# A change to a kernel

A Trainium2 kernel in Tile. Each change is traced through the code before it is run; then its result is given, and at the end why.

## The inputs

From the reference program:

~~~python
D_MODEL = 1024
BATCH = 1
SEQ = 512
DEPTH = 2
N_MIXERS = 2
RMS_EPS = 1e-6
GM_CHUNK = 128
GM_WIDTH = 2 * D_MODEL
GM_GROUPS = 8
GM_GROUP_DIM = GM_WIDTH // GM_GROUPS
RET_QK_DIM = 256
RET_HEADS = D_MODEL // RET_QK_DIM
RET_V_DIM = 2 * D_MODEL // RET_HEADS
RET_CHUNK = 128
ROPE_BASE = 10000.0
D_FF = 4 * D_MODEL
N_A = (DEPTH + 1) // 2
N_B = DEPTH // 2
kernel_name = "hybrid_gmlp_retention_trunk"
_drawn_inputs = setup_inputs
def setup_inputs(seed: int = 0) -> dict:
    key = jax.random.key(seed)
    ks = jax.random.split(key, 16)
    f32 = jnp.float32
    nrm = lambda k, shape, scale: jax.random.normal(k, shape, f32) * scale
    return {
        "x": nrm(ks[0], (BATCH, SEQ, D_MODEL), 1.0),
        "norm_mix_g": 1.0 + nrm(ks[1], (DEPTH, D_MODEL), 0.02),
        "norm_ffn_g": 1.0 + nrm(ks[2], (DEPTH, D_MODEL), 0.02),
        "a_w_in": nrm(ks[3], (N_A, D_MODEL, 2 * GM_WIDTH), D_MODEL ** -0.5),
        "a_b_in": nrm(ks[4], (N_A, 2 * GM_WIDTH), 0.02),
        "a_v_norm_g": 1.0 + nrm(ks[5], (N_A, GM_WIDTH), 0.02),
        "a_w_s": nrm(ks[6], (N_A, GM_GROUPS, GM_CHUNK, GM_CHUNK), GM_CHUNK ** -0.5),
        "a_b_s": 1.0 + nrm(ks[7], (N_A, GM_GROUPS, GM_CHUNK), 0.02),
        "a_w_out": nrm(ks[8], (N_A, GM_WIDTH, D_MODEL), GM_WIDTH ** -0.5),
        "b_w_in": nrm(ks[9], (N_B, D_MODEL, 2 * RET_HEADS * (RET_QK_DIM + RET_V_DIM)), D_MODEL ** -0.5),
        "b_head_norm_g": 1.0 + nrm(ks[10], (N_B, RET_HEADS * RET_V_DIM), 0.02),
        "b_w_out": nrm(ks[11], (N_B, RET_HEADS * RET_V_DIM, D_MODEL), (RET_HEADS * RET_V_DIM) ** -0.5),
        "mlp_w1": nrm(ks[12], (DEPTH, D_MODEL, D_FF), D_MODEL ** -0.5),
        "mlp_w2": nrm(ks[13], (DEPTH, D_FF, D_MODEL), D_FF ** -0.5),
        "final_norm_g": 1.0 + nrm(ks[14], (D_MODEL,), 0.02),
    }
def setup_inputs(seed=0):
    import zlib
    import numpy as np
    out = dict(_drawn_inputs(seed))
    spreads = {}
    factors = {'a_b_in': 2.947,
     'a_v_norm_g': 16.573,
     'a_b_s': 18.127,
     'b_head_norm_g': 147.601,
     'final_norm_g': 23.462,
     'norm_ffn_g': 4.578}
    for name, (base, spread) in spreads.items():
        noise = np.random.default_rng([zlib.crc32(name.encode()), seed]).standard_normal(out[name].shape)
        drawn = base * np.exp(spread * noise) if base else spread * noise
        out[name] = __import__('jax').numpy.asarray(drawn.astype(out[name].dtype))
    for name, factor in factors.items():
        out[name] = (out[name] * factor).astype(out[name].dtype)
    return out
~~~

## The kernel

This version passes the check below. Parts that the changes do not touch are left out, as marked.

~~~python
from contextlib import ExitStack
import numpy as np
import concourse.bass as bass
import concourse.tile as tile
from concourse import mybir
from concourse.masks import make_identity
from concourse._compat import with_exitstack
F32 = mybir.dt.float32
F32R = mybir.dt.float32r
I32 = mybir.dt.int32
AF = mybir.ActivationFunctionType
ALU = mybir.AluOpType
PSUM = bass.MemoryType.PSUM
P = 128
T = 512
D = 1024
KD = D // P
NT = T // P
FF = 4096
GW = 2048
H = 4
DK = 256
DV = 512
EPS = 1e-6
class Raw:
    def __init__(self, src, parts=1, adds=(), over=None):
        self.src, self.parts, self.tile, self.done = src, parts, None, 0
        self.adds, self.over, self.next, self.slot, self.split, self.uses = adds, over, None, None, 0, 0
        if over is not None:
            over.next = self
    def free(self):
        return self.split >= self.uses and (self.next is None or self.next.free())
class Piece:
    def __init__(self, raw, view, shape, raws=(), make=None, over=None):
        self.raws, self.view, self.shape = [raw, *raws], view, shape
        self.make, self.over = make, over
        self.src = self.hi = self.lo = None
def pieces_f(w, rows, cols):
    out = []
    for c in range(cols[0], cols[1], 256):
        raw = Raw(w[rows[0] : rows[1], c : c + 256].rearrange("(k p) n -> p k n", p=P))
        for i in range(2):
            out.append(Piece(raw, (slice(None), slice(None), slice(i * P, (i + 1) * P)), [P, 8, P]))
    return out
def pieces_t(w, rows, cols, parts=1):
    out = []
    for r in range(rows[0], rows[1], 512):
        raw = Raw(w[r : r + 512, cols[0] : cols[1]].rearrange("(k p) n -> p k n", p=P), parts)
        for i in range(2):
            out.append(Piece(raw, (slice(None), slice(2 * i, 2 * i + 2), slice(None)), [P, 2, 512]))
    return out
def pieces_o(w, rows, cols):
    out = []
    for c in range(cols[0], cols[1], 512):
        raw = Raw(w[rows[0] : rows[1], c : c + 512].rearrange("(k p) n -> p k n", p=P))
        for i in range(2):
            out.append(Piece(raw, (slice(None), slice(None), slice(i * 256, (i + 1) * 256)), [P, 4, 256]))
    return out
@with_exitstack
def trunk(ctx, tc, x, norm_mix_g, norm_ffn_g, a_w_in, a_b_in, a_v_norm_g, a_w_s, a_b_s, a_w_out,
# ... lines 61 to 63 left out
    keep = ctx.enter_context(tc.tile_pool(name="keep", bufs=1))
    wts = ctx.enter_context(tc.tile_pool(name="wts", bufs=3))
    bigp = ctx.enter_context(tc.tile_pool(name="bigp", bufs=17))
    work = ctx.enter_context(tc.tile_pool(name="work", bufs=2))
    psum = ctx.enter_context(tc.tile_pool(name="psum", bufs=6, space=PSUM))
    LOOK = 3
    extra = []
    def big(shape, dt, name):
        return bigp.tile(shape, dt, tag="big", name=name)
    def tmp(name, tag, bufs=2):
        return work.tile([P, T], F32, tag=tag, name=name, bufs=bufs)
    def zt(name):
        return tmp(name, "z", 4)
    def acc(name):
        return psum.tile([P, 512], F32, tag="acc", name=name, bufs=6)
    def mis(name):
        return psum.tile([P, 512], F32, tag="mis", name=name, bufs=2)
    def f32(ap):
        return ap.bitcast(F32)
    ident = keep.tile([P, P], F32, name="ident")
    onesr = keep.tile([P, P], F32R, name="onesr")
    rows = keep.tile([P, P], F32, name="rows")
    rows2 = keep.tile([16, P], F32, name="rows2")
    gT = keep.tile([P, 80], F32, name="gT")
    wide = keep.tile([P, D], F32, name="wide")
    rbc, r2bc = wide[:, 0:T], wide[:, T:D]
    r4 = keep.tile([P, NT], F32, name="r4")
    rh4 = keep.tile([P, NT], F32, name="rh4")
    ssqv = keep.tile([P, NT, 4], F32, name="ssqv")
    rs4 = keep.tile([P, NT], F32, name="rs4")
    ssf = keep.tile([P, NT, 2], F32, name="ssf")
    ms0 = keep.tile([P, NT], F32, name="ms0")
    mhalf = keep.tile([P, NT], F32, name="mhalf")
    keep.tile([P, 336], F32, name="fill")
# ... lines 98 to 112 left out
    nc.scalar.copy(out=onesr, in_=rows)
    MIX, FFN, VG, HG, BU = 0, 16, 32, 48, 64
    order, steps, raws, pending = [], [], [], []
    pos = {"raw": 0, "piece": 0, "low": 0, "done": 0}
    def load_part(r):
        s = r.src.shape[1] // r.parts
        i = r.done
        nc.sync.dma_start(out=r.tile[:, i * s : (i + 1) * s, :], in_=r.src[:, i * s : (i + 1) * s, :])
        r.done += 1
    def place(r):
# ... lines 123 to 126 left out
        if used.count("own") < 2:
            r.slot = "own"
            return wts.tile(shape, F32, tag="raw", name=name, bufs=2)
# ... lines 130 to 151 left out
    def prep_tiles(i):
        p = order[i]
        p.hi = wts.tile(p.shape, F32R, tag="wH", name=f"wH{i}", bufs=4)
        p.lo = wts.tile(p.shape, F32R, tag="wL", name=f"wL{i}", bufs=3)
    def prep(upto, low=None):
        low = upto if low is None else low
        while pos["piece"] < min(upto, len(order)):
            p = order[pos["piece"]]
            if p.over is not None:
                lower(order.index(p.over) + 1)
            while any(raws.index(r) >= pos["raw"] for r in p.raws):
                load_raws()
                if any(raws.index(r) >= pos["raw"] for r in p.raws):
                    lower(pos["low"] + 1)
            prep_tiles(pos["piece"])
            p.src = p.make() if p.make else p.raws[0].tile[p.view]
            nc.scalar.copy(out=p.hi, in_=p.src)
            pos["piece"] += 1
        lower(low)
    def lower(low):
        while pos["low"] < min(low, len(order)):
            p = order[pos["low"]]
            nc.vector.tensor_sub(out=p.lo, in0=p.src, in1=f32(p.hi))
            for r in p.raws:
                r.split += 1
            pos["low"] += 1
            load_raws()
    def launch(g):
        if next(g, "end") != "end":
            pending.append(g)
    def advance():
        for g in list(pending):
            if next(g, "end") == "end":
                pending.remove(g)
    def flush():
        while pending:
            advance()
    def refill():
        n = pos["done"]
        prep(n + (LOOK if n >= 4 else 1), n + (LOOK - 1 if n >= 4 else 1))
    def step(fn, *ps):
        for p in ps:
            order.append(p)
            raws.extend(r for r in p.raws if r not in raws)
            for r in p.raws:
                r.uses += 1
        steps.append((fn, ps))
    def do(fn):
        step(lambda: fn())
    def mm3(ps, ah, al, bh, bl, start, stop, resumed=False):
        for i, (a, b) in enumerate(((ah, bh), (ah, bl), (al, bh))):
            nc.tensor.matmul(ps, lhsT=a, rhs=b, start=start and i == 0, stop=stop and i == 2, skip_group_check=resumed)
    state = {}
    def norm_chunk(k, gcol):
        norm_split(k, gcol)
        squares(k, gcol)
    def fresh_h(k):
        if k % 4 == 0:
            for h, n in ((hH, "hH"), (hL, "hL")):
                t = big([P, 4, T], F32R, f"{n}{k}")
                h[k : k + 4] = [t[:, i, :] for i in range(4)]
    def norm_split(k, gcol):
        fresh_h(k)
        g = gT[:, gcol + k : gcol + k + 1]
        nc.vector.tensor_scalar_mul(hH[k], xT[k], g)
        nc.vector.scalar_tensor_tensor(out=hL[k], in0=xT[k], scalar=g, in1=f32(hH[k]), op0=ALU.mult, op1=ALU.subtract)
    def squares(k, gcol):
        if k == 0:
            state["ssq"] = tmp(f"ssq{gcol}", "ssq", 1)
            nc.scalar.activation(state["ssq"], xT[k], AF.Square)
        else:
            sq = tmp(f"sq{gcol}_{k}", "sq")
            nc.scalar.activation(sq, xT[k], AF.Square)
            nc.gpsimd.tensor_tensor(out=state["ssq"], in0=state["ssq"], in1=sq, op=ALU.add)
    def rsqrt(dst, a, n):
        nc.gpsimd.tensor_tensor(out=dst, in0=a, in1=mhalf[:, 0:n], op=ALU.pow)
    def over_tokens(v):
        return v.unsqueeze(2).broadcast_to([P, NT, P])
    def by_token(v):
        return v.rearrange("p (n j) -> p n j", j=P)
    diag_mask = ident.unsqueeze(1).broadcast_to([P, NT, P])
    def split(src, name, low=nc.vector):
        tag = "uz" if src.shape[1] == T else "small"
        hi, lo = [work.tile(list(src.shape), F32R, tag=tag, name=f"{name}_{i}", bufs=2) for i in range(2)]
        nc.scalar.copy(out=hi, in_=src)
        low.tensor_tensor(out=lo, in0=src, in1=f32(hi), op=ALU.subtract)
        return hi, lo
    def stats(ssq, dst, scale, name):
        hi, lo = split(ssq, f"st_{name}", nc.gpsimd)
        yield
        ps = mis(f"st_{name}")
        nc.tensor.matmul(ps, lhsT=onesr, rhs=hi, start=True, stop=False)
        nc.tensor.matmul(ps, lhsT=onesr, rhs=lo, start=False, stop=True)
        own = tmp(f"own_{name}", "uz")
        a = work.tile([P, NT], F32, tag="ms", name=f"ms_{name}", bufs=2)
        nc.vector.tensor_tensor(out=by_token(own), in0=by_token(ps), in1=diag_mask, op=ALU.mult)
        nc.vector.tensor_reduce(out=a, in_=by_token(own), op=ALU.add, axis=mybir.AxisListType.X)
        nc.vector.tensor_scalar(out=a, in0=a, scalar1=scale, scalar2=EPS, op0=ALU.mult, op1=ALU.add)
        rsqrt(dst, a, NT)
        yield
    def spread(src, dst, name):
        d = []
        for part in split(src, f"sp_{name}"):
            dg = work.tile([P, T], F32R, tag="uz", name=f"dg{len(d)}_{name}", bufs=2)
            nc.vector.tensor_tensor(out=by_token(dg), in0=diag_mask, in1=over_tokens(f32(part)), op=ALU.mult)
            d.append(dg)
        yield
        ps = mis(f"bc_{name}")
        nc.tensor.matmul(ps, lhsT=onesr, rhs=d[0], start=True, stop=False)
        nc.tensor.matmul(ps, lhsT=onesr, rhs=d[1], start=False, stop=True)
        nc.scalar.copy(out=dst, in_=ps)
    def norm(name, wide=True, square=False):
        yield from stats(state["ssq"], r4, 1.0 / D, name)
        if wide:
            yield from spread(r4, rbc, name)
            if square:
                nc.scalar.activation(r2bc, rbc, AF.Square)
    def mm_f(p, ps, bH, bL, ks, last):
        for k in ks:
            mm3(ps, p.hi[:, k, :], p.lo[:, k, :], bH[k], bL[k], k == 0, k == last)
    def mm_o(p, t, ps, bH, bL):
        ts = slice(t * P, (t + 1) * P)
        for k in range(4):
            mm3(ps, p.hi[:, k, ts], p.lo[:, k, ts], bH[:, k, :], bL[:, k, :], k == 0, k == 3)
    def feat(p, bufs, evac, name, behind=None, bank=acc):
        def run(p):
            ps = bank(name)
            mm_f(p, ps, *bufs(), range(8), 7)
            advance()
            refill()
            if behind:
                behind()
            launch(evac(ps))
        step(run, p)
    def feat_late(p, q, bufs, evacs, name, cut, behind=None):
        def run(p, q):
            pa, pb = acc(f"{name}a"), acc(f"{name}b")
            flush()
            for ks in (range(cut), range(cut, 8)):
                for r, ps in ((p, pa), (q, pb)):
                    mm_f(r, ps, *bufs(), ks, 7)
            advance()
            refill()
            if behind:
                behind()
            launch(evacs[0](pa))
            launch(evacs[1](pb))
        step(run, p, q)
    def tokens(plist, bufs, evac, name, behind=None, last=None, banks=(acc,) * 4):
        accs = {}
        behind = behind or {}
        def one(i):
            def run(p):
                if i == 0:
                    for n in range(NT):
                        accs[n] = banks[n](f"{name}_{n}")
                aH, aL = bufs()
                for n in range(NT):
                    s = slice(n * P, (n + 1) * P)
                    for k in range(2):
                        kk = 2 * i + k
                        mm3(accs[n], aH[kk][:, s], aL[kk][:, s], p.hi[:, k, :], p.lo[:, k, :], kk == 0, kk == 7)
                advance()
                refill()
                if i in behind:
                    behind[i]()
                if i == 3:
                    for n in range(NT):
                        launch(evac(n, accs[n]))
            return run
        for i, p in enumerate(plist[:2] if last else plist):
            step(one(i), p)
        if last:
            step(lambda *ps: last(bufs, accs, evac, *ps), *plist[2:])
    def hs():
        return hH, hL
    win = a_w_in[0]
# ... lines 329 to 331 left out
    def load_x(b, h=None):
        s = slice(0, 256) if h is None else slice(h * P, (h + 1) * P)
        nc.sync.dma_start(out=xr2[b // 2][:, b % 2, :, s], in_=xb[:, :, b * 256 + s.start : b * 256 + s.stop])
    def load_a():
        bx["v"] = big([P, GW], F32, "bvb")
        nc.sync.dma_start(out=bx["v"], in_=a_b_in[0, GW : 2 * GW].partition_broadcast(P))
        bx["ws"] = big([P, 2, 8, P], F32, "ws")
        nc.sync.dma_start(out=bx["ws"][:, 0], in_=a_w_s[0].rearrange("g t s -> t g s"))
    def columns(src, lo, hi):
        n = hi - lo
        ps = mis(f"g_t{lo}")
        nc.tensor.transpose(ps[:, 0:n], src[0:n, :], ident[0:n, 0:n])
        nc.vector.tensor_copy(gT[:, lo:hi], ps[:, 0:n])
    def x_chunk(k, first=None):
        ps = (mis, acc)[k // 2 % 2](f"xt{k}")
        for n in range(NT):
# ... lines 348 to 359 left out
    def ws_prep():
        w = bx["ws"]
        for i in range(2):
            ps = mis(f"wst{i}")
            for g in range(4):
                nc.tensor.transpose(ps[:, g * P : (g + 1) * P], w[:, 0, 4 * i + g, :], ident)
            nc.scalar.copy(out=w[:, 1, 4 * i : 4 * i + 4, :], in_=ps.rearrange("p (g t) -> p g t", t=P))
        nc.gpsimd.affine_select(out=w[:, 1], in_=w[:, 1], pattern=[[0, 8], [1, P]], compare_op=ALU.is_ge, fill=0.0, base=0, channel_multiplier=-1)
        bsh = bx["bs"] = w[:, 0]
        nc.sync.dma_start(out=bsh, in_=a_b_s[0].partition_broadcast(P))
    def evac_v(j):
        def ev(n, ps):
            if n == 0:
                v_raw[j] = big([P, NT, 512], F32, f"v{j}")
            z, v = zt(f"vz{j}_{n}"), v_raw[j][:, n, :]
            nc.vector.scalar_tensor_tensor(out=z, in0=ps, scalar=r4[:, n : n + 1], in1=bx["v"][:, j * 512 : (j + 1) * 512], op0=ALU.mult, op1=ALU.add)
            nc.scalar.activation(v, z, AF.Gelu_apprx_tanh)
            nc.scalar.activation(z, v, AF.Square, accum_out=ssqv[:, n, j : j + 1])
            return iter(())
        return ev
    def v_stats():
        s = work.tile([P, NT], F32, tag="ms", name="ssv", bufs=2)
        a = work.tile([P, NT], F32, tag="ms2", name="msv", bufs=1)
        nc.vector.tensor_reduce(out=s, in_=ssqv, op=ALU.add, axis=mybir.AxisListType.X)
        nc.vector.tensor_scalar(out=a, in0=s, scalar1=1.0 / GW, scalar2=EPS, op0=ALU.mult, op1=ALU.add)
        rsqrt(rs4, a, NT)
        v_scale(0)
    def v_scale(j):
        for n in range(NT):
            v = v_raw[j][:, n, :]
            nc.scalar.activation(v, v, AF.Copy, scale=rs4[:, n : n + 1])
    def evac_u(f):
        def ev(ps):
            j, c = f // 4, f % 4
            if c == 0:
                gu[j] = big([P, 4, T], F32, f"gu{j}")
            z = zt(f"uz{f}")
            nc.vector.tensor_mul(z, ps, rbc)
            nc.scalar.activation(gu[j][:, c, :], z, AF.Gelu_apprx_tanh, bias=gT[:, BU + f : BU + f + 1])
            return iter(())
        return ev
    def gate(f):
        j, c, g = f // 4, f % 4, f // 2
        ps = mis(f"sg{f}")
# ... lines 404 to 423 left out
        launch(gen())
    def evac_x(gcol=None, scaled=False):
        def ev(i, ps):
            if scaled:
                t = tmp(f"xs{i}", "uz")
                nc.vector.tensor_mul(t, ps, r2bc)
                nc.vector.tensor_add(xT[i], xT[i], t)
            else:
                nc.vector.tensor_add(xT[i], xT[i], ps)
            if gcol is not None:
                norm_chunk(i, gcol)
        return ev
    def out_piece(p, i, h, name, gcol=None, between=None, behind=None, act=None, bank=acc, scaled=False):
        ev = evac_x(gcol, scaled)
        hi, lo = act or (yH, yL)
        def run(p):
            for t in range(2):
                ps = bank(f"{name}{h}_{i}{t}")
                mm_o(p, t, ps, hi[h], lo[h])
                if t == 1:
                    advance()
                    refill()
                    if behind:
                        behind()
                elif between:
                    between()
                ev(2 * i + t, ps)
        step(run, p)
    def nxt(g, times=1):
        return lambda: [next(g, None) for _ in range(times)]
    nrm = norm("mix0")
    vl = [pieces_t(win, (0, D), (GW + 512 * j, GW + 512 * (j + 1)), parts=4 if j == 0 else 1) for j in range(4)]
    accs0 = {}
    def two_chunks(i):
        prep(i + 2)
        for k in (2 * i + 2, 2 * i + 3):
            x_chunk(k)
        for k in (2 * i, 2 * i + 1):
            squares(k, MIX)
    def first_chunk(k):
        p = order[0]
        x_chunk(k, [lambda: nc.scalar.copy(out=p.hi[:, k, :], in_=p.raws[0].tile[:, k, :]),
                    lambda: nc.vector.tensor_sub(out=p.lo[:, k, :], in0=p.raws[0].tile[:, k, :], in1=f32(p.hi[:, k, :]))])
    def v0(i):
        def run(p):
            if i == 0:
                for n in range(NT):
                    accs0[n] = acc(f"v0_{n}")
            if i in (1, 2):
                two_chunks(i)
            for k in range(2):
                kk = 2 * i + k
                if i == 0 and k == 1:
                    two_chunks(0)
                if i == 3:
                    prep(5 + k)
                    if k == 0:
                        squares(6, MIX)
                        squares(7, MIX)
                    else:
                        next(nrm)
                wh, wl = p.hi[:, k, :], p.lo[:, k, :]
                for j, (h, w) in enumerate(((hH, wh), (hH, wl), (hL, wh))):
                    if kk == 0 and j == 1:
                        first_chunk(1)
                    for n in range(NT):
                        nc.tensor.matmul(accs0[n], lhsT=h[kk][:, n * P : (n + 1) * P], rhs=w, start=kk == 0 and j == 0, stop=kk == 7 and j == 2)
                if i == 2 and k == 0:
                    columns(rows, 16, 80)
            if i == 3:
                next(nrm)
                for n in range(NT):
                    launch(evac_v(0)(n, accs0[n]))
                next(nrm)
        return run
    for i, p in enumerate(vl[0]):
        step(v0(i), p)
    tokens(vl[1], hs, evac_v(1), "v1", banks=(acc, acc, mis, mis))
    tokens(vl[2], hs, evac_v(2), "v2", {0: nxt(nrm), 1: ws_prep})
    tokens(vl[3], hs, evac_v(3), "v3")
    ul = [pieces_f(win, (0, D), (512 * j, 512 * (j + 1))) for j in range(4)]
    ol = [pieces_o(a_w_out[0], (512 * j, 512 * (j + 1)), (0, D)) for j in range(4)]
    def U(j, i, f=None):
        feat(ul[j][i], hs, evac_u(4 * j + i), f"u{j}_{i}", (lambda: gate(f)) if f is not None else None)
    def O(j, i, f=None):
        out_piece(ol[j][i], i, j, "o", FFN if j == 3 else None, behind=(lambda: gate(f)) if f is not None else None)
    do(advance)
    U(0, 0)
# ... lines 512 to 535 left out
    for i in range(4):
        O(2, i, 13 + i if i < 3 else None)
    do(flush)
    for i in range(4):
        O(3, i)
    aH, aL, aF, tok = {}, {}, {}, {}
    def evac_n(l, q, i):
        def ev(ps):
# ... lines 544 to 547 left out
            if ("rbc", l) in state:
                r = zt(f"r{i}")
                nc.vector.scalar_tensor_tensor(out=r, in0=ps, scalar=0.0, in1=rbc, op0=ALU.max, op1=ALU.mult)
                nc.scalar.activation(a, r, AF.Square)
                return
            nc.scalar.activation(a, ps, AF.Relu)
            while ("rbc", l) not in state:
                yield
            nc.vector.tensor_mul(a, a, rbc)
# ... lines 557 to 559 left out
    def split_a(l, i):
        b = 6 + i // 4
        if i % 4 == 0:
            aH[b] = big([P, 4, T], F32R, f"aH{l}_{i}")
            aL[b] = big([P, 4, T], F32R, f"aL{l}_{i}")
        h, lo, a = aH[b][:, i % 4, :], aL[b][:, i % 4, :], aF[b][:, i % 4, :]
        nc.scalar.copy(out=h, in_=a)
        nc.vector.tensor_sub(out=lo, in0=a, in1=f32(h))
    def last_acts():
        return tuple([d[j][:, c, :] for j in (6, 7) for c in range(4)] for d in (aH, aL))
    def seven(w, row, col, a, dst, name, plan=range(7), behind={}):
        def part(i, j):
            r, c = row + 512 * i, col + 512 * j
            return w[r : r + 512, c : c + 512].rearrange("(k p) n -> p k n", p=P)
        t1 = Raw(part(0, 0), adds=[part(0, 1)])
        t2 = Raw(part(1, 1), adds=[part(1, 1)], over=t1)
        t4 = Raw(part(1, 0), adds=[part(1, 0)], over=t2)
        wraws = [Raw(part(0, 0)), t1, Raw(part(1, 0)), t2, Raw(part(1, 1)), Raw(part(0, 1), adds=[part(1, 1)]), t4]
        pl = [[Piece(r, (slice(None), slice(2 * i, 2 * i + 2), slice(None)), [P, 2, 512]) for i in range(2)] for r in wraws]
        parts, banks = {}, {}
        BANK = "acbacaa"
        FIRST = (0, 1, 2)
        OUT = [((0, 0), ALU.add), ((1, 1), ALU.add), ((0, 0), ALU.add), ((0, 1), ALU.subtract), ((0, 1), ALU.add), ((1, 1), ALU.subtract), ((1, 0), ALU.add)]
        def one(s, i):
            then = dict(zip(plan, plan[1:])).get(s)
            def run(p):
                bk = BANK[s]
                if i == 0 and s in FIRST:
                    banks[bk] = [acc(f"sm{name}{bk}{t}") for t in range(2)]
                for t in range(2):
                    for k in range(2):
                        kk = 2 * i + k
                        mm3(banks[bk][t], *parts[s](kk, t), p.hi[:, k, :], p.lo[:, k, :], s in FIRST and kk == 0, kk == 3, True)
                advance()
                refill()
                if i == 0 and then is not None:
                    parts[then] = a(then)
                if (s, i) in behind:
                    behind[s, i]()
                if i == 1:
                    (m, n), op = OUT[s]
                    for t in range(2):
                        v = dst[n][:, 2 * m + t, :]
                        if (n, m) in fresh:
                            nc.scalar.activation(v, banks[bk][t], AF.Copy, scale=1.0 if op == ALU.add else -1.0)
                        else:
                            nc.vector.tensor_tensor(out=v, in0=v, in1=banks[bk][t], op=op)
                    fresh.discard((n, m))
            return run
        def begin():
            parts[plan[0]] = a(plan[0])
        return t1, begin, [lambda s=s: [step(one(s, i), pl[s][i]) for i in range(2)] for s in plan]
    lo_t, hi_t = slice(0, T // 2), slice(T // 2, T)
    def half(v):
        return v.rearrange("p (k t) -> p k t", t=T // 2)
    def side_split(sp):
        return lambda k, t: tuple(sp[:, j, k, t * P : (t + 1) * P] for j in range(2))
    def side_acts(b, name):
        sums = {}
        def block(h, ts, c):
            return aF[b + h][:, 2 * c : 2 * c + 2, ts]
        def src(s, c):
            if s in (0, 2, 6):
                return block(*((0, lo_t), None, (1, lo_t), None, None, None, (1, hi_t))[s], c)
            if s == 1:
                sums["s", c] = half(tmp(f"sa{name}{c}", "uz"))
                nc.vector.tensor_sub(out=sums["s", c], in0=block(0, hi_t, c), in1=block(1, hi_t, c))
            elif s == 3:
                nc.vector.tensor_sub(out=sums["s", c], in0=sums["s", c], in1=block(0, lo_t, c))
            elif s == 4:
                nc.vector.tensor_add(out=sums["s", c], in0=sums["s", c], in1=block(1, lo_t, c))
            else:
                sums["d", c] = half(tmp(f"sd{name}{c}", "sq"))
                nc.vector.tensor_sub(out=sums["d", c], in0=block(0, lo_t, c), in1=block(0, hi_t, c))
                return sums["d", c]
            return sums["s", c]
        def make(s):
            sp = big([P, 2, 4, T // 2], F32R, f"sp{name}{s}")
            for c in range(2):
                v = src(s, c)
                hi, lo = sp[:, 0, 2 * c : 2 * c + 2, :], sp[:, 1, 2 * c : 2 * c + 2, :]
                nc.scalar.copy(out=hi, in_=v)
                nc.vector.tensor_sub(out=lo, in0=v, in1=f32(hi))
            return side_split(sp)
        return make
    def side_h(gcol, name):
        sums = {}
        def g(k):
            return gT[:, gcol + k : gcol + k + 1]
        def scaled(c, k0, ts):
            t = half(sums["all"][:, 2 + c, :])
            for i in range(2):
                k = k0 + 2 * c + i
                nc.scalar.activation(t[:, i, :], xT[k][:, ts], AF.Copy, scale=g(k))
            return t
        def combine(out, c, k0, ts, t):
            for i in range(2):
                k = k0 + 2 * c + i
                nc.vector.scalar_tensor_tensor(out=out[:, i, :], in0=xT[k][:, ts], scalar=g(k), in1=t[:, i, :], op0=ALU.mult, op1=ALU.subtract)
        def make(s):
            if s in (0, 2, 6):
                k0, t0 = ((0, 0), None, (4, 0), None, None, None, (4, 2))[s]
                return lambda k, t: tuple(v[k0 + k][:, (t0 + t) * P : (t0 + t + 1) * P] for v in (hH, hL))
            sp = big([P, 2, 4, T // 2], F32R, f"sp{name}{s}")
            for c in range(2):
                hi, lo = sp[:, 0, 2 * c : 2 * c + 2, :], sp[:, 1, 2 * c : 2 * c + 2, :]
                if s == 1:
                    if c == 0:
                        sums["all"] = big([P, 4, T], F32, f"sa{name}")
                    v = half(sums["all"][:, c, :])
                    combine(v, c, 0, hi_t, scaled(c, 4, hi_t))
                elif s == 5:
                    v = scaled(c, 0, hi_t)
                    combine(v, c, 0, lo_t, v)
                else:
                    v = half(sums["all"][:, c, :])
                    combine(v, c, 0 if s == 3 else 4, lo_t, v)
                if s == 3:
                    nc.scalar.activation(hi, v, AF.Copy, scale=-1.0)
                    nc.vector.scalar_tensor_tensor(out=lo, in0=v, scalar=-1.0, in1=f32(hi), op0=ALU.mult, op1=ALU.subtract)
                else:
                    nc.scalar.copy(out=hi, in_=v)
                    nc.vector.tensor_sub(out=lo, in0=v, in1=f32(hi))
            return side_split(sp)
        return make
    fresh = set()
    def dense(l, hooks):
        pl = pieces_f(mlp_w1[l], (0, D), (0, 1024))
        do(lambda: extra.append(big([P, 2048], F32, f"more{l}")))
        feat_late(pl[0], pl[1], hs, (evac_n(l, 0, 0), evac_n(l, 0, 1)), f"up{l}0", 7)
        for i in range(2, 8):
            feat(pl[i], hs, evac_n(l, 0, i), f"up{l}0_{i}", hooks.get(i))
        for q in range(3):
            pl = pieces_f(mlp_w1[l], (0, D), (1024 * (q + 1), 1024 * (q + 2)))
            _, first, products = seven(mlp_w2[l], 1024 * q, 0, side_acts(2 * q, f"{l}{q}"), tok, f"{l}{q}", (0, 1, 2, 3, 5, 4, 6) if q == 2 else range(7))
            do(first)
            i = j = 0
            for what in "upupupupuupuupp" if q == 2 else "upupupupupupupu":
                if what == "p":
                    products[j]()
                    j += 1
                    if q == 2 and j == 7:
                        do(lambda: [split_a(l, i) for i in range(4, 8)])
                else:
                    feat(pl[i], hs, evac_n(l, q + 1, i), f"up{l}{q + 1}_{i}", bank=mis)
                    i += 1
                    if q == 2 and i == 8:
                        do(lambda: [split_a(l, i) for i in range(4)])
        do(lambda: extra.clear())
    def got_rbc(l, g):
        next(g, None)
        state["rbc", l] = True
    nrm_f0 = norm("ffn0")
    def tok0():
        for c in range(2):
            tok[c] = big([P, NT, 512], F32, f"ytok{c}")
        fresh.update((n, m) for n in range(2) for m in range(2))
    def down_last(gcol, ahead):
        pl = pieces_f(mlp_w2[0], (3072, 4096), (0, D))
        ev = evac_x(gcol)
        def back(i):
            ps = mis(f"yt{i}")
            for n in range(NT):
                nc.tensor.transpose(ps[:, n * P : (n + 1) * P], tok[i // 4][:, n, (i % 4) * P : (i % 4 + 1) * P], ident)
            nc.vector.tensor_add(xT[i], xT[i], ps)
        def evac(i):
            return lambda ps: (ev(i, ps), iter(()))[1]
        feat_late(pl[0], pl[1], last_acts, (evac(0), evac(1)), "dn0", 4, lambda: (back(0), back(1)))
        for i in range(2, 8):
            feat(pl[i], last_acts, evac(i), f"dn0_{i}", lambda i=i: back(i))
            if i in ahead:
                ahead[i]()
    do(tok0)
    dense(0, {2: nxt(nrm_f0), 3: nxt(nrm_f0), 4: nxt(nrm_f0), 5: lambda: got_rbc(0, nrm_f0)})
    do(flush)
    bw = b_w_in[0]
    QW, KW, VW, GWT = 0, H * DK, 2 * H * DK, 2 * H * DK + H * DV
    vF, hooks = {}, {}
    t1, begin_v, vprod = seven(bw, 0, VW, side_h(MIX + 8, "v"), vF, "v", (0, 1, 2, 3, 5, 4, 6), hooks)
    down_last(MIX + 8, {4: lambda: raws.append(t1)})
    nrm1 = norm("mix1")
    tab, qk, vv, pp, oo, gt = {}, {}, {}, {}, {}, {}
    POFF = [0, 512, 896, 1152]
    def load_b():
        tab["t"] = big([P, 4, T], F32, "tab")
        tab["raw"] = [zt(f"trg{i}") for i in range(2)]
        for i in range(2):
            nc.sync.dma_start(out=tab["raw"][i], in_=trig[:, i, :])
        load_decay(0)
    def load_decay(h):
        nc.sync.dma_start(out=tab["t"][:, 2:4, :], in_=decay[:, h : h + 2, :])
    def trig_scaled():
        for i in range(2):
            nc.vector.tensor_mul(tab["t"][:, i, :], tab["raw"][i], rbc)
    def split_v(h, ns):
        if 0 in ns:
            vv[h] = [big([P, NT, DV], F32R, f"vv{n}{h}") for n in "HL"]
        for n in ns:
            hi, lo, v = vv[h][0][:, n, :], vv[h][1][:, n, :], vF[h][:, n, :]
            nc.scalar.activation(hi, v, AF.Copy, scale=r4[:, n : n + 1])
            nc.vector.scalar_tensor_tensor(out=lo, in0=v, scalar=r4[:, n : n + 1], in1=f32(hi), op0=ALU.mult, op1=ALU.subtract)
    def rope(h, which, pa, pb):
        cos, sin = tab["t"][:, 0, :], tab["t"][:, 1, :]
        if which == 0:
            qk[h] = (big([P, 4, T], F32R, f"qkH{h}"), big([P, 4, T], F32R, f"qkL{h}"))
        while "tab" not in state:
            yield
        m = [zt(f"m{h}{which}{i}") for i in range(4)]
        nc.vector.tensor_mul(m[0], pa, cos)
        nc.vector.tensor_mul(m[3], pa, sin)
        nc.vector.tensor_mul(m[1], pb, sin)
        nc.vector.tensor_mul(m[2], pb, cos)
        nc.gpsimd.tensor_tensor(out=m[0], in0=m[0], in1=m[1], op=ALU.subtract)
        nc.gpsimd.tensor_tensor(out=m[2], in0=m[2], in1=m[3], op=ALU.add)
        yield
        for i, mm in ((0, m[0]), (1, m[2])):
            hi, lo = qk[h][0][:, 2 * which + i, :], qk[h][1][:, 2 * which + i, :]
            nc.scalar.copy(out=hi, in_=mm)
            nc.vector.tensor_sub(out=lo, in0=mm, in1=f32(hi))
    def qk_pieces(h, behind, banks=acc):
        out = []
        for which in range(2):
            c0 = (QW, KW)[which] + h * DK
            pl = pieces_f(bw, (0, D), (c0, c0 + DK))
            got = []
            def evac(ps, which=which, got=got):
                got.append(ps)
                return rope(h, which, *got) if len(got) == 2 else iter(())
            for i in range(2):
                n = 2 * which + i
                out.append(lambda p=pl[i], evac=evac, n=n, bank=(acc, banks)[which]: feat(p, hs, evac, f"qk{h}{n}", behind.get(n), bank))
        return out
    def qk_unit(h, behind={}):
        for p in qk_pieces(h, behind):
            p()
    def evac_vv(h):
        def ev(n, ps):
            if n == 0:
                vv[h] = (big([P, NT, DV], F32R, f"vvH{h}"), big([P, NT, DV], F32R, f"vvL{h}"))
            hi, lo = vv[h][0][:, n, :], vv[h][1][:, n, :]
            nc.scalar.activation(hi, ps, AF.Copy, scale=r4[:, n : n + 1])
            nc.vector.scalar_tensor_tensor(out=lo, in0=ps, scalar=r4[:, n : n + 1], in1=f32(hi), op0=ALU.mult, op1=ALU.subtract)
            return iter(())
        return ev
    def scores(h, j):
        if j == 0:
            pp[h] = (big([P, 1280], F32R, f"pH{h}"), big([P, 1280], F32R, f"pL{h}"))
        qh, ql = qk[h]
        n = T - j * P
        ps = mis(f"sc{h}{j}")
        js, iss = slice(j * P, (j + 1) * P), slice(j * P, T)
        for d in range(2):
            mm3(ps[:, :n], qh[:, 2 + d, js], ql[:, 2 + d, js], qh[:, d, iss], ql[:, d, iss], d == 0, d == 1)
        def gen():
            pm = tmp(f"pm{h}{j}", "sq")
            hi, lo = pp[h][0][:, POFF[j] : POFF[j] + n], pp[h][1][:, POFF[j] : POFF[j] + n]
            nc.vector.tensor_mul(pm[:, :n], ps[:, :n], tab["t"][:, 2 + h % 2, :n])
            nc.scalar.copy(out=hi, in_=pm[:, :n])
            yield
            nc.vector.tensor_sub(out=lo, in0=pm[:, :n], in1=f32(hi))
        launch(gen())
    def av(h, c):
        if c == 0:
            oo[h] = gt[h] if h < 3 else big([P, 4, T], F32, f"o{h}")
        vhi, vlo = vv[h]
        ph, pl = pp[h]
        ps = mis(f"av{h}{c}")
        cs = slice(c * P, (c + 1) * P)
        for j in range(NT):
            s = slice(POFF[j], POFF[j] + T - j * P)
            mm3(ps[:, j * P :], vhi[:, j, cs], vlo[:, j, cs], ph[:, s], pl[:, s], j == 0, j == NT - 1)
        def gen():
            o = oo[h][:, c, :]
            if c == 0:
                state["ssqh"] = tmp(f"ssqh{h}", "ssq", 1)
                nc.scalar.activation(state["ssqh"], ps, AF.Square)
            else:
                sq = tmp(f"sqh{h}{c}", "sq")
                nc.scalar.activation(sq, ps, AF.Square)
                nc.gpsimd.tensor_tensor(out=state["ssqh"], in0=state["ssqh"], in1=sq, op=ALU.add)
            gain = gT[:, HG + 4 * h + c : HG + 4 * h + c + 1]
            if h < 3:
                nc.vector.scalar_tensor_tensor(out=o, in0=ps, scalar=gain, in1=o, op0=ALU.mult, op1=ALU.mult)
                return
            nc.scalar.activation(o, ps, AF.Copy, scale=gain)
            yield
            yield
            nc.vector.tensor_mul(o, o, gt[h][:, c, :])
        launch(gen())
    def head_norm(h):
        yield from stats(state["ssqh"], rh4, 1.0 / DV, f"h{h}")
        yield from spread(rh4, r2bc, f"h{h}")
    def make_y(h, cs):
        if 0 in cs:
            yH[h] = big([P, 4, T], F32R, f"ryH{h}")
            yL[h] = big([P, 4, T], F32R, f"ryL{h}")
        def gen():
            for c in cs:
                nc.vector.tensor_mul(oo[h][:, c, :], oo[h][:, c, :], r2bc)
                nc.scalar.copy(out=yH[h][:, c, :], in_=oo[h][:, c, :])
            for c in cs:
                nc.vector.tensor_sub(out=yL[h][:, c, :], in0=oo[h][:, c, :], in1=f32(yH[h][:, c, :]))
            return
            yield
        launch(gen())
    def evac_g(h, c):
        def ev(ps):
            if c == 0:
                gt[h] = big([P, 4, T], F32, f"gt{h}")
            z = zt(f"gz{h}{c}")
            nc.vector.tensor_mul(z, ps, rbc)
            nc.scalar.activation(gt[h][:, c, :], z, AF.Silu)
            return iter(())
        return ev
    def v_unit(h, behind=None):
        tokens(pieces_t(bw, (0, D), (VW + h * DV, VW + (h + 1) * DV)), hs, evac_vv(h), f"vv{h}", behind)
    def g_unit(h, behind):
        pl = pieces_f(bw, (0, D), (GWT + h * DV, GWT + (h + 1) * DV))
        for i in range(4):
            feat(pl[i], hs, evac_g(h, i), f"g{h}_{i}", behind.get(i))
    def o_unit(h, gcol=None, behind=None):
        behind = behind or {}
        pl = pieces_o(b_w_out[0], (h * DV, (h + 1) * DV), (0, D))
        for i in range(4):
            out_piece(pl[i], i, h, "ro", gcol, between=behind.get((i, 0)), behind=behind.get(i))
    def each(fn, h):
        return {i: (lambda i=i: fn(h, i)) for i in range(4)}
    def finish_head(h):
        g = head_norm(h)
        return {0: nxt(g, 3), (2, 0): nxt(g), 2: lambda: make_y(h, (0, 1)), 3: lambda: make_y(h, (2, 3))}
    def both(*fns):
        return lambda: [f() for f in fns]
    def with_scores(h, of):
        hn, sc = head_norm(of), each(scores, h)
        fin = {0: nxt(hn), 1: nxt(hn, 2), 2: both(nxt(hn), lambda: make_y(of, (0, 1))), 3: lambda: make_y(of, (2, 3))}
        return {i: both(sc[i], fin[i]) for i in range(4)}
    def begin_values():
        extra.append(big([P, 2048], F32, "morev"))
        fresh.update((n, m) for n in range(2) for m in range(2))
        for n in range(2):
            vF[n] = big([P, NT, DV], F32, f"vF{n}")
        load_b()
        begin_v()
    def norm_ready():
        next(nrm1, None)
        trig_scaled()
        state["tab"] = True
    hooks.update({(0, 0): nxt(nrm1), (1, 0): norm_ready})
    do(begin_values)
    turns = qk_pieces(0, {0: nxt(nrm1, 2)}, mis) + qk_pieces(1, {}, mis)
    vprod[0]()
    turns[0]()
    for p, t in zip(vprod[1:], turns[1:]):
        t()
        p()
    turns[7]()
    do(lambda: extra.clear())
    sc = each(scores, 0)
    g_unit(0, {0: sc[0], 1: both(sc[1], lambda: split_v(0, (0, 1))), 2: both(sc[2], lambda: split_v(0, (2, 3))), 3: sc[3]})
    g_unit(1, each(av, 0))
    vs = with_scores(1, 0)
    v_unit(2, {0: vs[0], 1: both(vs[1], lambda: split_v(1, (0, 1))), 2: both(lambda: split_v(1, (2, 3)), vs[2]), 3: vs[3]})
    do(lambda: load_decay(2))
    g_unit(2, each(av, 1))
    o_unit(0, behind=finish_head(1))
    qk_unit(2)
    o_unit(1, behind=each(scores, 2))
    qk_unit(3, each(av, 2))
    v_unit(3, with_scores(3, 2))
    g_unit(3, each(av, 3))
    o_unit(2, behind=finish_head(3))
    o_unit(H - 1, gcol=FFN + 8)
    def to_tokens(c, n):
        if n == 0:
            tok[c] = big([P, NT, 512], F32, f"xtok{c}")
        ps = mis(f"tt{c}{n}")
        for k in range(4):
            nc.tensor.transpose(ps[:, k * P : (k + 1) * P], xT[4 * c + k][:, n * P : (n + 1) * P], ident)
        nc.scalar.copy(out=tok[c][:, n, :], in_=ps)
    nrm_f1 = norm("ffn1")
    def evac_last(c):
        def ev(n, ps):
            xv = tok[c][:, n, :]
            nc.vector.tensor_add(xv, xv, ps)
            nc.scalar.activation(tmp(f"fsq{c}{n}", "sq"), xv, AF.Square, accum_out=ssf[:, n, c : c + 1])
            if c == 0:
                nc.vector.tensor_scalar(out=ms0[:, n : n + 1], in0=ssf[:, n, 0:1], scalar1=1.0 / D, scalar2=EPS, op0=ALU.mult, op1=ALU.add)
                nc.gpsimd.tensor_tensor(out=xv, in0=xv, in1=wide[:, 0:512], op=ALU.mult)
            return iter(())
        return ev
    def finish(n):
        a, y = [work.tile([P, 1], F32, tag=f"f{i}", name=f"f{i}_{n}", bufs=2) for i in "ay"]
        nc.vector.scalar_tensor_tensor(out=a, in0=ssf[:, n, 1:2], scalar=1.0 / D, in1=ms0[:, n : n + 1], op0=ALU.mult, op1=ALU.add)
        rsqrt(y, a, 1)
        o = [zt(f"out{i}{n}") for i in range(2)]
        nc.vector.scalar_tensor_tensor(out=o[1], in0=tok[1][:, n, :], scalar=y, in1=wide[:, 512:D], op0=ALU.mult, op1=ALU.mult)
        nc.sync.dma_start(out=out[0, n * P : (n + 1) * P, 512:1024], in_=o[1])
        nc.scalar.activation(o[0], tok[0][:, n, :], AF.Copy, scale=y)
        nc.scalar.dma_start(out=out[0, n * P : (n + 1) * P, 0:512], in_=o[0])
    def ends(bufs, accs, evac, *ps):
        aH, aL = bufs()
        for n in range(NT):
            s = slice(n * P, (n + 1) * P)
            for i, p in enumerate(ps):
                for k in range(2):
                    kk = 4 + 2 * i + k
                    mm3(accs[n], aH[kk][:, s], aL[kk][:, s], p.hi[:, k, :], p.lo[:, k, :], False, kk == 7)
            launch(evac(n, accs[n]))
            finish(n)
    tt = {2: [(0, 0), (0, 1)], 3: [(0, 2)], 4: [(0, 3)], 5: [(1, 0)], 6: [(1, 1)], 7: [(1, 2), (1, 3)]}
    norms = {2: nxt(nrm_f1), 3: nxt(nrm_f1), 4: nxt(nrm_f1), 5: lambda: got_rbc(1, nrm_f1)}
    def behind_up0(i):
        for a in tt[i]:
            to_tokens(*a)
        if i in norms:
            norms[i]()
    def load_gain():
        nc.sync.dma_start(out=wide, in_=final_norm_g.partition_broadcast(P))
# ... lines 978 to 995 left out
    def warm_up(n):
        warm = mis("warm")
        for _ in range(n):
            nc.tensor.matmul(warm[:, 0:P], lhsT=ident, rhs=ident, start=True, stop=True)
# ... lines 1000 to 1005 left out
    for fn, ps in steps:
# ... lines 1007 to 1010 left out
_INS = ["x", "norm_mix_g", "norm_ffn_g", "a_w_in", "a_b_in", "a_v_norm_g", "a_w_s", "a_b_s", "a_w_out",
        "b_w_in", "b_head_norm_g", "b_w_out", "mlp_w1", "mlp_w2", "final_norm_g"]
_OUTS = [((1, T, D), "float32")]
def _tables():
    f = np.float32
    lin = np.arange(DK // 2, dtype=f) * f(1.0 / (DK // 2 - 1))
    lin[-1] = 1.0
    inv = f(1.0) / np.power(10000.0, lin.astype(np.float64)).astype(f)
    ang = (np.arange(T, dtype=f)[:, None] * inv[None, :]).astype(np.float64)
    trig = np.stack([np.cos(ang).T, np.sin(ang).T], axis=1).astype(f)
    lg = np.log((f(1.0) - f(2.0) ** (f(-5.0) - np.arange(H, dtype=f))).astype(f)).astype(np.float64)
    diff = np.arange(T)[None, :] - np.arange(P)[:, None]
    dec = np.where(diff[None] >= 0, np.exp(lg[:, None, None] * np.maximum(diff, 0)[None]), 0.0)
    dec = (dec * DK**-0.5).astype(f).transpose(1, 0, 2)
    return np.ascontiguousarray(trig), np.ascontiguousarray(dec)
def kernel(**inputs):
# ... lines 1027 to 1033 left out
    for name, a in given:
        a = np.ascontiguousarray(a)
        arrays[f"in_{name}_dram"] = a
        args.append(nc.dram_tensor(f"in_{name}_dram", a.shape, mybir.dt.from_np(a.dtype), kind="ExternalInput").ap())
    for i, (shape, dtype) in enumerate(_OUTS):
        dt = mybir.dt.from_np(np.dtype(dtype))
        args.append(nc.dram_tensor(f"out_{i}_dram", shape, dt, kind="ExternalOutput").ap())
# ... lines 1041 to 1046 left out
~~~

## The check

Each version is built for the chip and then run in the instruction-level simulator with its race detector on. The run must end, and the outputs must be finite and agree with the reference within bounds. A version can fail by a data race, a semaphore race, a deadlock, NaN or inf, wrong values, a read of memory that it has not written, or a refusal by the build. The simulator fills memory that was never written with NaN and refuses most reads of bytes that still belong to an earlier tile. Tile gives a tile its slot at its first write; tiles of one tag take their slots in the order in which the code first writes them, while other ready work may be reordered; a deadlock over slots is found when the kernel is built. The race detector takes semaphore waits and drains, with what follows from them, as order. Queue order serves between TensorE's matmuls and transposes, except in the row-tile case below; on another engine it does not order a compute instruction's write after an earlier compute instruction's read, whatever the distance. It also counts as data races, when nothing orders them, two engines on one PSUM bank and 32-partition quadrant, reads included; two matmuls from different row tiles of one tiling mode into one bank and quadrant; and two Pool instructions in which different Q7 cores both read or both write the same 16 partitions, the cores being counted from each operand's start partition. A wait on an engine's compute instruction covers its earlier compute instructions. Most reads of SBUF or PSUM bytes last written under another tensor's name are refused, padding included.

## Change 1, to the kernel above

~~~diff
--- before.py
+++ after.py
@@ -273,15 +273,18 @@
         ts = slice(t * P, (t + 1) * P)
         for k in range(4):
             mm3(ps, p.hi[:, k, ts], p.lo[:, k, ts], bH[:, k, :], bL[:, k, :], k == 0, k == 3)
-    def feat(p, bufs, evac, name, behind=None, bank=acc):
+    def feat(p, bufs, evac, name, behind=None, bank=acc, first=False):
         def run(p):
             ps = bank(name)
             mm_f(p, ps, *bufs(), range(8), 7)
             advance()
             refill()
+            if first:
+                launch(evac(ps))
             if behind:
                 behind()
-            launch(evac(ps))
+            if not first:
+                launch(evac(ps))
         step(run, p)
     def feat_late(p, q, bufs, evacs, name, cut, behind=None):
         def run(p, q):
@@ -492,6 +495,7 @@
                     columns(rows, 16, 80)
             if i == 3:
                 next(nrm)
+                prep(7)
                 for n in range(NT):
                     launch(evac_v(0)(n, accs0[n]))
                 next(nrm)
@@ -635,11 +639,13 @@
             return sums["s", c]
         def make(s):
             sp = big([P, 2, 4, T // 2], F32R, f"sp{name}{s}")
+            vs = []
             for c in range(2):
-                v = src(s, c)
-                hi, lo = sp[:, 0, 2 * c : 2 * c + 2, :], sp[:, 1, 2 * c : 2 * c + 2, :]
-                nc.scalar.copy(out=hi, in_=v)
-                nc.vector.tensor_sub(out=lo, in0=v, in1=f32(hi))
+                vs.append(src(s, c))
+                nc.scalar.copy(out=sp[:, 0, 2 * c : 2 * c + 2, :], in_=vs[c])
+            for c in range(2):
+                hi, lo = (sp[:, j, 2 * c : 2 * c + 2, :] for j in range(2))
+                nc.vector.tensor_sub(out=lo, in0=vs[c], in1=f32(hi))
             return side_split(sp)
         return make
     def side_h(gcol, name):
@@ -661,25 +667,29 @@
                 k0, t0 = ((0, 0), None, (4, 0), None, None, None, (4, 2))[s]
                 return lambda k, t: tuple(v[k0 + k][:, (t0 + t) * P : (t0 + t + 1) * P] for v in (hH, hL))
             sp = big([P, 2, 4, T // 2], F32R, f"sp{name}{s}")
+            if s == 1:
+                sums["all"] = big([P, 4, T], F32, f"sa{name}")
+            vs = []
             for c in range(2):
-                hi, lo = sp[:, 0, 2 * c : 2 * c + 2, :], sp[:, 1, 2 * c : 2 * c + 2, :]
-                if s == 1:
-                    if c == 0:
-                        sums["all"] = big([P, 4, T], F32, f"sa{name}")
-                    v = half(sums["all"][:, c, :])
-                    combine(v, c, 0, hi_t, scaled(c, 4, hi_t))
-                elif s == 5:
-                    v = scaled(c, 0, hi_t)
+                if s in (1, 5):
+                    t = scaled(c, *((4, hi_t) if s == 1 else (0, hi_t)))
+                if s == 5:
+                    v = t
                     combine(v, c, 0, lo_t, v)
                 else:
                     v = half(sums["all"][:, c, :])
-                    combine(v, c, 0 if s == 3 else 4, lo_t, v)
+                    if s == 1:
+                        combine(v, c, 0, hi_t, t)
+                    else:
+                        combine(v, c, 0 if s == 3 else 4, lo_t, v)
+                nc.scalar.activation(sp[:, 0, 2 * c : 2 * c + 2, :], v, AF.Copy, scale=-1.0 if s == 3 else 1.0)
+                vs.append(v)
+            for c in range(2):
+                hi, lo = (sp[:, j, 2 * c : 2 * c + 2, :] for j in range(2))
                 if s == 3:
-                    nc.scalar.activation(hi, v, AF.Copy, scale=-1.0)
-                    nc.vector.scalar_tensor_tensor(out=lo, in0=v, scalar=-1.0, in1=f32(hi), op0=ALU.mult, op1=ALU.subtract)
+                    nc.vector.scalar_tensor_tensor(out=lo, in0=vs[c], scalar=-1.0, in1=f32(hi), op0=ALU.mult, op1=ALU.subtract)
                 else:
-                    nc.scalar.copy(out=hi, in_=v)
-                    nc.vector.tensor_sub(out=lo, in0=v, in1=f32(hi))
+                    nc.vector.tensor_sub(out=lo, in0=vs[c], in1=f32(hi))
             return side_split(sp)
         return make
     fresh = set()
@@ -735,7 +745,7 @@
     bw = b_w_in[0]
     QW, KW, VW, GWT = 0, H * DK, 2 * H * DK, 2 * H * DK + H * DV
     vF, hooks = {}, {}
-    t1, begin_v, vprod = seven(bw, 0, VW, side_h(MIX + 8, "v"), vF, "v", (0, 1, 2, 3, 5, 4, 6), hooks)
+    t1, begin_v, vprod = seven(bw, 0, VW, side_h(MIX + 8, "v"), vF, "v", range(7), hooks)
     down_last(MIX + 8, {4: lambda: raws.append(t1)})
     nrm1 = norm("mix1")
     tab, qk, vv, pp, oo, gt = {}, {}, {}, {}, {}, {}
@@ -772,6 +782,8 @@
         nc.gpsimd.tensor_tensor(out=m[0], in0=m[0], in1=m[1], op=ALU.subtract)
         nc.gpsimd.tensor_tensor(out=m[2], in0=m[2], in1=m[3], op=ALU.add)
         yield
+        if h == 0:
+            yield
         for i, mm in ((0, m[0]), (1, m[2])):
             hi, lo = qk[h][0][:, 2 * which + i, :], qk[h][1][:, 2 * which + i, :]
             nc.scalar.copy(out=hi, in_=mm)
@@ -787,7 +799,7 @@
                 return rope(h, which, *got) if len(got) == 2 else iter(())
             for i in range(2):
                 n = 2 * which + i
-                out.append(lambda p=pl[i], evac=evac, n=n, bank=(acc, banks)[which]: feat(p, hs, evac, f"qk{h}{n}", behind.get(n), bank))
+                out.append(lambda p=pl[i], evac=evac, n=n, bank=(acc, banks)[which]: feat(p, hs, evac, f"qk{h}{n}", behind.get(n), bank, h > 0))
         return out
     def qk_unit(h, behind={}):
         for p in qk_pieces(h, behind):
@@ -873,10 +885,12 @@
         return ev
     def v_unit(h, behind=None):
         tokens(pieces_t(bw, (0, D), (VW + h * DV, VW + (h + 1) * DV)), hs, evac_vv(h), f"vv{h}", behind)
+    def g_pieces(h, behind={}, banks=(acc,) * 4):
+        pl = pieces_f(bw, (0, D), (GWT + h * DV, GWT + (h + 1) * DV))
+        return [lambda i=i: feat(pl[i], hs, evac_g(h, i), f"g{h}_{i}", behind.get(i), banks[i]) for i in range(4)]
     def g_unit(h, behind):
-        pl = pieces_f(bw, (0, D), (GWT + h * DV, GWT + (h + 1) * DV))
-        for i in range(4):
-            feat(pl[i], hs, evac_g(h, i), f"g{h}_{i}", behind.get(i))
+        for p in g_pieces(h, behind):
+            p()
     def o_unit(h, gcol=None, behind=None):
         behind = behind or {}
         pl = pieces_o(b_w_out[0], (h * DV, (h + 1) * DV), (0, D))
@@ -894,7 +908,7 @@
         fin = {0: nxt(hn), 1: nxt(hn, 2), 2: both(nxt(hn), lambda: make_y(of, (0, 1))), 3: lambda: make_y(of, (2, 3))}
         return {i: both(sc[i], fin[i]) for i in range(4)}
     def begin_values():
-        extra.append(big([P, 2048], F32, "morev"))
+        extra.extend(big([P, 2048], F32, f"morev{i}") for i in range(2))
         fresh.update((n, m) for n in range(2) for m in range(2))
         for n in range(2):
             vF[n] = big([P, NT, DV], F32, f"vF{n}")
@@ -906,7 +920,7 @@
         state["tab"] = True
     hooks.update({(0, 0): nxt(nrm1), (1, 0): norm_ready})
     do(begin_values)
-    turns = qk_pieces(0, {0: nxt(nrm1, 2)}, mis) + qk_pieces(1, {}, mis)
+    turns = qk_pieces(0, {0: nxt(nrm1, 2)}, mis) + g_pieces(0, banks=(acc, mis) * 2)
     vprod[0]()
     turns[0]()
     for p, t in zip(vprod[1:], turns[1:]):
@@ -915,7 +929,7 @@
     turns[7]()
     do(lambda: extra.clear())
     sc = each(scores, 0)
-    g_unit(0, {0: sc[0], 1: both(sc[1], lambda: split_v(0, (0, 1))), 2: both(sc[2], lambda: split_v(0, (2, 3))), 3: sc[3]})
+    qk_unit(1, {0: both(sc[0], lambda: split_v(0, (0, 1))), 1: both(sc[1], lambda: split_v(0, (2, 3))), 2: sc[2], 3: sc[3]})
     g_unit(1, each(av, 0))
     vs = with_scores(1, 0)
     v_unit(2, {0: vs[0], 1: both(vs[1], lambda: split_v(1, (0, 1))), 2: both(lambda: split_v(1, (2, 3)), vs[2]), 3: vs[3]})
~~~

### Trace

1. The hunks in order.
 - `feat` gains `first`, which puts `launch(evac(ps))` ahead of `behind()`.
 - `v0`, i == 3, gains `prep(7)`: tags wH (4 slots), wL (3 slots), raw.
 - `side_acts.make`: both `hi` copies come before both `lo` subtractions; tags sq, uz, big.
 - `side_h.make`: same reordering; `sums["all"]` is created after `sp`, and `hi` is always an ACTIVATE Copy with scale ±1.
 - The plan for "v" goes from (0,1,2,3,5,4,6) to `range(7)`; PSUM banks a, b, c.
 - `rope` takes one more `yield` for head 0.
 - `qk_pieces` passes `h > 0` as `first`; `g_pieces` is split out of `g_unit`.
 - `begin_values` puts two 8 KiB tiles in `extra` instead of one.
 - Gate pieces of head 0 swap places with the qk pieces of head 1; `split_v(0, ...)` moves behind qk1 pieces 0 and 1.

2. Does `prep(7)` take a slot still in use? By k = 1, `prep(6)` has prepared pieces 0 to 5, high and low. Piece 6 high takes the fourth-back slot, that of piece 2. Piece 6 low takes the third-back slot, that of piece 3. The call stands after the `for k in range(2)` loop, so every matmul of piece 3 is written before the slot's next tile. The raw of pieces 6 and 7 is the fourth, and pieces 2 and 3 of the second are already lowered, so an own slot can come free. `load_raws` and `place` are partly left out. The next `refill` asks for at least 7, and an already prepared count is skipped by `while pos["piece"] < min(...)`. This closes.

3. `side_acts`: does holding `vs` exceed a tag? For s = 5 two `sd` tiles of tag sq are live together, and the tag has 2 buffers. Both first writes fit, and the subtractions that release them follow without another sq tile between. For s = 1, 3, 4 `sums["s", c]` differs by c, so c = 1 cannot overwrite what `vs[0]` names. For 0, 2, 6 the views are reads of `aF`. Each half of `sp` is written in full before `side_split` reads it. Closed.

4. `side_h`: s = 1 gets `scaled(c, 4, hi_t)`, then combines with k0 = 0, as before. s = 5 gets `scaled(c, 0, hi_t)` and combines in place, as before. s = 3 uses k0 = 0, s = 4 uses 4. The low part for s = 3 is −v − hi with hi = round(−v). Slices 0, 1 carry the running sum and 2, 3 the scaled values; c = 1 leaves c = 0's slices alone. The values are unchanged.

5. Does the new product order break a sum? `BANK = "acbacaa"`: bank a takes s = 0, 3, 5, 6; bank c takes 1, 4; bank b takes 2. Swapping 4 and 5 changes neither chain: a still has 3 before 5 before 6, c has 1 before 4. `OUT` 4 adds to (0,1), first set by s = 3; `OUT` 5 subtracts from (1,1), first set by s = 1. `side_h` s = 4 reads slices 0, 1 and s = 5 writes 2, 3, so their order is free. The raw chain t1, t2, t4 is needed at s = 1, 3, 6 either way. Both hooks, (0,0) and (1,0), keep their places.

6. `rope(0, 0)` by hand. It is launched at turn 1 and yields for "tab". The hook (1,0) sets "tab" after that step's `advance`; product 1's second step writes the four m tiles; turn 2 spends the new yield; product 2's first step writes hi and lo. Tag z has 4 slots: two `trg` tiles, read in `trig_scaled`, then four m. `rope(0, 1)` writes its m at turn 3, yields in product 3's first step and finishes in its second. The first `gz` tile comes at turn 4, after that. `scores(0, j)` comes much later, so qk0 is written. Closed.

7. PSUM. acc (6): a0, a1, qk00, qk01, c0, c1, then b0, b1 on the slots of qk00 and qk01, whose readers were written in product 1's second step. Bank b is evacuated in product 2, so g0_0 and g0_2 on acc find the two slots. On mis (2) the norm tiles, then qk02 and qk03 are read at turn 3; g0_1 and g0_3 follow. The gate needs `rbc`, written at (1,0), before turn 4. The Trainium skill's PSUM page states that engines must be kept apart by bank and quadrant; here each live tile has its own bank, and reuse waits on the reader.

8. Big slots (17), taking xT as two tiles, since its lines are left out. At the peak after turn 4: h 4, xT 2, vF 2, tab 1, extra 2, sa 1, sp 2, qk0 2, gt0 1, the raw chain t1, t2, t4 1 = 18. The old arrangement had one extra fewer and no `gt0` there, and qk1's two came only after turn 5. The 18th demand would only wait for the earlier `sp`, which finished matmuls release.

9. After the products: h 4, xT 2, vF 2, tab 1, qk0 2, gt0 1 = 12, and at most two extras with raws not yet split, 14. First writes run pH0, vvH0, vvL0 = 17, then pL0 as an 18th. Is that a cycle? vF[0] ends with `split_v(0, (2, 3))`, which writes only vv tiles already placed and needs no pL0; extras end with `lower`, which needs neither. qkH1 and qkL1 then wait at most for the extras or for qk0, which ends with `sc[3]`; scores need mis banks, freed by the `pm` multiply, independent of qk1. Other ready work may pass the waiting write. No cycle appears.

10. `first` for heads 1 to 3: the second piece launches `rope`, which writes m, and the next `advance` writes hi and lo. For head 1 the last rope finishes at g1_0's `advance`, before gz10 and before `scores(1, 0)` in `v_unit(2)`. `split_v(0, ...)` reads vF[0] after all seven products and r4 after `stats`. `av(0, 0)` takes `gt[0]`, whose four chunks were written by turn 7. `turns` has 4 + 4 entries, so `turns[7]` exists.

11. No fault is found. The riskiest place is the big tag with two extras; its closing line is `split_v(0, (2, 3))` behind qk1 piece 1, which releases vF[0] without needing the waiting tile. How `place` uses a second entry in `extra` is left out. The forecast is that the version ends with unchanged values.

Verdict before the run: it passes the check (chance of passing: 85 in 100).

### Result

The version deadlocked.

~~~text
DeadlockException: Deadlock detected!
Tile raw81_5176 (needed by I-5177, InstDMACopy from kernel.py::120) is waiting for a slot of tag 'raw' of pool 'wts' (bufs=2); all of that tag's slots are held by raw77_4898, raw79_5046.
Tile pL0_5129 (needed by I-5171, InstTensorTensor from kernel.py::831) is waiting for a slot of tag 'big' of pool 'bigp' (bufs=17); all of that tag's slots are held by gt0_4878, hH0_4215, hH4_4347, hL0_4216, hL4_4348, morev0_4481, morev1_4482, pH0_5128, qkH0_4625, qkL0_4626, tab_4485, vF0_4483, vF1_4484, vvH0_5140, vvL0_5141, xT0_86, xT1_87.
If the tiles on a line above must be live at the same time, raise bufs= for their tag or give some of them another tag.
  line 1055, in kernel: with _tile.TileContext(nc) as tc:
~~~

## Trying a fix

`pL0_5129` is the 18th claim on `bigp`: h 4, xT 2, `vF` 2, qk0 2, vv0 2, `tab`, `gt0`, `pH0` and `morev0`, `morev1` make 17. Its first write, I-5171, runs in qk1 piece 1's `advance()`. The vector reads that would free a slot, `lower` and `split_v(0, (2, 3))`, follow it and did not pass. So raw77 stays, and I-5177 cannot place raw81. The two-tile `extra.extend` sets this off: raw78 and raw80 likely took the extras before `extra.clear()`, at turns 5 and 7, and outlive qk1 piece 2. Releasing `vF[0]` sooner is not enough: qkH1 and qkL1 need two slots at qk1 piece 2. Both extras must end before qk1, so clearing belongs ahead of turn 5.

~~~diff
--- before.py
+++ after.py
@@ -924,9 +924,10 @@
     vprod[0]()
     turns[0]()
-    for p, t in zip(vprod[1:], turns[1:]):
+    for i, (p, t) in enumerate(zip(vprod[1:], turns[1:])):
+        if i == 4:
+            do(lambda: extra.clear())
         t()
         p()
     turns[7]()
-    do(lambda: extra.clear())
     sc = each(scores, 0)
     qk_unit(1, {0: both(sc[0], lambda: split_v(0, (0, 1))), 1: both(sc[1], lambda: split_v(0, (2, 3))), 2: sc[2], 3: sc[3]})
~~~

The raws still in the extras are likely raw73 and raw76, lowered at turns 5 and 7. `pL0` is then the 16th tile; `split_v(0, (2, 3))` frees `vF[0]`, and qkH1 and qkL1 bring the total to exactly 17. Raw78 onward use the two own slots, each loaded before its piece is prepared. The risks are that zero margin, the left-out `place`, and a race that the deadlock hid. A pass is more likely than not. Chance of passing: 80 in 100.

The patched version passed the check.

The passing run confirms that clearing `extra` before turn 5 cures the deadlock; the patched version was not run on a chip. "Both extras must end before qk1" is false: qk0's last readers are `scores(0, 3)` matmuls on `nc.tensor`, so once `pL0` is placed, the slots of qk0 can serve qkH1 and qkL1. As far as the printed code shows, "Releasing `vF[0]` sooner is not enough" falls with it. Raw placement was guessed from left-out lines. Later raws lose the extras; one `morev` would also make `pL0` the 17th tile.

## Why change 1 failed

The rule is from the message and the stated Tile behaviour: first writes of one tag take slots in written order, and a write beyond `bufs` needs a release. Under `tc.manual_schedule()`, which this kernel enters for every engine, a release that is written later on the waiting write's own queue never comes, because nothing on that queue may pass that write. In the starting kernel `pL0` came before `vvH0` and `vvL0`, with one `morev`: by the same count it fitted the last slot.

On a chip. The build stops while the instructions are being ordered, so no program exists and nothing reaches a chip.

The trace in hindsight. Step 9 went wrong. It formed the circle's material correctly, up to "then pL0 as an 18th", and then closed it with "Other ready work may pass the waiting write". Here `tc.manual_schedule()` keeps each engine in written order, so nothing on the write's own queue may pass it, and the sentence was taken as a guarantee.

It also leaned on `split_v(0, (2, 3))` needing no `pL0`, without asking where it is written. In `feat`, `advance()` stands before `refill()` and `behind()`. Likewise "extras end with `lower`, which needs neither" asked what `lower` needs, not on which engine and behind what it is written. Laying out piece 1's `run` and the steps after it in order would have shown both. qk0 could not free a slot for `pL0` either: `scores(0, 3)` needs a mis bank, and the vector multiply that frees the bank of `scores(0, 1)` is written after that `advance()`. Step 11 repeated the false closure by naming that split as the closing line. The peak of 18 in step 8 does not decide the case.

To carry over. When a change adds tiles to a full tag or moves first writes in it, list for each tile beyond `bufs` whether the last use that frees a slot is written before its first write. Under `tc.manual_schedule()`, a release written later, on an engine the waiting write also uses or dependent on such work, should not be counted on.
